# A change to a kernel

A Trainium2 kernel in Tile. Each change is traced through the code before it is run; then its result is given, and at the end why.

## The inputs

From the reference program:

~~~python
D_MODEL = 2048
BATCH = 1
SEQ = 256
DEPTH = 1
CHUNK = 64
PLE_DIM = 256
EPS = 1e-6
ATT_HEAD_DIM = 64
ATT_WIDTH = D_MODEL // 2
ATT_HEADS = ATT_WIDTH // ATT_HEAD_DIM
BAND_CHUNKS = 9
MAX_REL_DIST = 256
GLA_HEADS = 4
GLA_WIDTH = D_MODEL // 2
GLA_DV = GLA_WIDTH // GLA_HEADS
GLA_KEY_WIDTH = GLA_WIDTH // 2
GLA_DK = GLA_KEY_WIDTH // GLA_HEADS
GLA_GATE_RANK = 16
GLA_GATE_TAU = 16.0
MIX_WIDTH = ATT_WIDTH + GLA_WIDTH
IN_SPLITS = (ATT_WIDTH, ATT_WIDTH, ATT_WIDTH,
             GLA_KEY_WIDTH, GLA_KEY_WIDTH,
             GLA_WIDTH, GLA_WIDTH,
             GLA_GATE_RANK)
IN_PROJ_WIDTH = sum(IN_SPLITS)
D_FF = 5632
CONV_WIDTH = 3
HEAD_DIM = 128
ATTN_HEADS = 8
RET_HEADS = 8
ATTN_WIDTH = ATTN_HEADS * HEAD_DIM
RET_WIDTH = RET_HEADS * HEAD_DIM
MIX_WIDTH_2 = ATTN_WIDTH + RET_WIDTH
IN_COLS = 3 * ATTN_WIDTH + 4 * RET_WIDTH
D_FF_2 = -(-(8 * D_MODEL) // (3 * 256)) * 256
MOBA_BLOCK = 256
MOBA_TOPK = 3
MOBA_Q_CHUNK = 32
RET_CHUNK = 128
RMS_EPS = 1e-6
def setup_inputs(seed=0):
    out = dict(first_inputs(seed))
    for name, value in second_inputs(seed + 1).items():
        if name != "x":
            out[name + "_2"] = value
    return out
def setup_inputs(seed=0):
    import zlib
    import numpy as np
    out = dict(_drawn_inputs(seed))
    spreads = {}
    factors = {'b_ffn_conv': 3.295,
     'norm_ple_w': 5.771,
     'q_norm_2': 8.0,
     'k_norm_2': 8.0,
     'g_ret_2': 2.937,
     'g_ple_2': 22.1,
     'b_ple_gate_2': 200.0}
    for name, (base, spread) in spreads.items():
        noise = np.random.default_rng([zlib.crc32(name.encode()), seed]).standard_normal(out[name].shape)
        drawn = base * np.exp(spread * noise) if base else spread * noise
        out[name] = __import__('jax').numpy.asarray(drawn.astype(out[name].dtype))
    for name, factor in factors.items():
        out[name] = (out[name] * factor).astype(out[name].dtype)
    return out
~~~

## The kernel

This version passes the check below. Parts that the changes do not touch are left out, as marked.

~~~python
import numpy as np
import concourse.bass as bass
from concourse import mybir
F32 = mybir.dt.float32
F32R = mybir.dt.float32r
I32 = mybir.dt.int32
AF = mybir.ActivationFunctionType
ALU = mybir.AluOpType
PSUM = bass.MemoryType.PSUM
P = 128
T = 256
D = 2048
KT = D // P
FF = 5632
EPS = 1e-6
FMIN = float(np.finfo(np.float32).min)
NEG = -1e30
HALVES = ((0, 24), (24, 44))
def weight_plan():
    tiles = []
    def gemm(kts, chunks):
        for ch in chunks:
            for k in range(kts[0], kts[1], 2):
                tiles.append((k, ch))
    def cols(name, bounds):
        return [[(name, a, b)] for a, b in bounds]
    def even(name, lo, hi, step=512):
        return cols(name, [(c, c + step) for c in range(lo, hi, step)])
    full = (0, KT)
    gemm(full, even("w_in", 0, 2048))
    gemm(full, cols("w_in", [(2048, 2560), (2560, 2816)]))
    gemm(full, [[("w_in", 2816, 3072), ("w_in", 6144, 6160)]])
    gemm(full, even("w_in", 3072, 6144))
    gemm(full, even("w_out", 0, D))
    for a, b in HALVES:
        gemm(full, [[("w_ffn_up", c * 256, c * 256 + 256), ("w_ffn_up", FF + c * 256, FF + c * 256 + 256)]
                    for c in range(a // 2, b // 2)])
        gemm((a, b), even("w_ffn_down", 0, D))
    for c in range(4):
        gemm(full, even("w_ple_gate", c * 512, c * 512 + 512))
        gemm((0, 2), even("w_ple_proj", c * 512, c * 512 + 512))
    gemm(full, even("w_in_2", 0, 7168))
    gemm(full, even("w_o_2", 0, D))
    for a, b in HALVES:
        gemm(full, [[("w_gate_2", c * 256, c * 256 + 256), ("w_up_2", c * 256, c * 256 + 256)]
                    for c in range(a // 2, b // 2)])
        gemm((a, b), even("w_down_2", 0, D))
    for c in range(4):
        gemm(full, even("w_ple_gate_2", c * 512, c * 512 + 512))
        gemm((0, 2), even("w_ple_proj_2", c * 512, c * 512 + 512))
    return tiles
def plan_offsets(tiles):
    out, off = [], 0
    for k, ch in tiles:
        w = sum(b - a for _, a, b in ch)
        out.append((off, w))
        off += P * 2 * w
    return out, off
VEC = [
# ... lines 60 to 64 left out
VOFF = {}
# ... lines 66 to 69 left out
NV = _o
class Net:
    LOADS = 7
    HI = 4
    LO = 3
    def __init__(self, nc, tc, pools, ins, out):
        self.nc, self.tc = nc, tc
        self.sp, self.wp, self.ps = pools
        self.ins, self.out = ins, out
        self.plan = weight_plan()
        self.offs, _ = plan_offsets(self.plan)
        self.i = 0
        self.raw, self.H, self.L = {}, {}, {}
        self.ev, self.side = [], []
        self.done = set()
        self.nacc = 0
        self.forced = []
    def t(self, tag, shape, dt=F32, bufs=1, name=None):
        return self.sp.tile(shape, dt, tag=tag, name=name or tag, bufs=bufs)
    def psum(self, tag, bufs):
        return self.ps.tile([P, 512], F32, tag=tag, name=tag, bufs=bufs)
    def acc(self):
        return self.psum("acc", 4)
    def sc(self):
        return self.psum("sc", 2)
    def tr(self):
        return self.psum("tr", 1)
    def pv(self):
        return self.psum("pv", 1)
    def load(self, i):
        if i >= len(self.plan):
            return
        off, w = self.offs[i]
        r = self.wp.tile([P, 1024], F32, tag="raw", name="raw", bufs=4)
        self.nc.sync.dma_start(
            r[:, : 2 * w], self.ins["weights"][off : off + P * 2 * w].rearrange("(p f) -> p f", p=P))
        self.raw[i] = r
    def split_hi(self, i):
        if i >= len(self.plan):
            return
        w2 = 2 * self.offs[i][1]
        h = self.wp.tile([P, 1024], F32R, tag="wh", name="wh", bufs=5)
        self.nc.scalar.activation(h[:, :w2], self.raw[i][:, :w2], AF.Copy)
        self.H[i] = h
    def split_lo(self, i):
        if i >= len(self.plan):
            return
        w2 = 2 * self.offs[i][1]
        l = self.wp.tile([P, 1024], F32R, tag="wl", name="wl", bufs=4)
        self.nc.vector.tensor_sub(l[:, :w2], self.raw.pop(i)[:, :w2], self.H[i][:, :w2].bitcast(F32))
        self.L[i] = l
    def slot(self):
        i = self.i
        self.i += 1
        self.split_hi(i + self.HI)
        self.split_lo(i + self.LO)
        self.load(i + self.LOADS)
        self.tick()
        return self.H.pop(i), self.L.pop(i), self.offs[i][1]
    def step(self, q, j=0):
        g = q[j]
        try:
            next(g)
        except StopIteration:
            q.remove(g)
    def tick(self):
        if self.ev:
            self.step(self.ev)
        if self.side:
            self.step(self.side)
    def need(self, key):
        n = 0
        while key not in self.done:
            n += 1
            assert n < 10000 and (self.ev or self.side), key
            self.tick()
        if n:
            self.forced.append((self.i, key, n))
    def freeing(self, c, g):
        for v in g:
            if v:
                self.done.add(("acc", c))
            else:
                yield
        self.done.add(("acc", c))
    def wait(self, key):
        while key not in self.done:
            yield
    def begin_chunk(self):
        c = self.nacc
        self.nacc += 1
        if c >= 2:
            self.need(("acc", c - 2))
        return c, [self.acc(), self.acc()]
    def mm(self, out, lhsT, rhs, start, stop, **kw):
        self.nc.tensor.matmul(out, lhsT, rhs, start=start, stop=stop, skip_group_check=True, **kw)
    def prod_b(self, acts, acc, width=512):
        nk = len(acts)
        for kk in range(nk // 2):
            for j in range(2):
                if acts[2 * kk + j][2] is not None:
                    self.need(acts[2 * kk + j][2])
            H, L, w = self.slot()
            assert w == width
            for j in range(2):
                k = 2 * kk + j
                xh, xl, _ = acts[k]
                for b in range(width // P):
                    o = acc[b // 2][:, (b % 2) * T : (b % 2) * T + T]
                    sl = slice(j * w + b * P, j * w + b * P + P)
                    self.mm(o, H[:, sl], xh, k == 0 and b % 2 == 0, False)
                    self.mm(o, H[:, sl], xl, False, False)
                    self.mm(o, L[:, sl], xh, False, k == nk - 1)
    def prod_a(self, acts, acc, width=512):
        nk = len(acts)
        for kk in range(nk // 2):
# ... lines 186 to 190 left out
            for j in range(2):
                k = 2 * kk + j
                xh, xl, _ = acts[k]
                for t in range(2):
# ... lines 195 to 199 left out
                    self.mm(o, xl[:, ts], H[:, sl], False, k == nk - 1)
    def chunk(self, kind, acts, evict, width=512):
        c, acc = self.begin_chunk()
        (self.prod_a if kind == "A" else self.prod_b)(acts, acc, width)
        self.ev.append(self.freeing(c, evict(acc)))
    def v2(self, ap):
        return ap.rearrange("p (b t) -> p b t", b=2)
    def bc2(self, ap):
        return ap.unsqueeze(1).broadcast_to([P, 2, ap.shape[-1]])
    def col(self, name, j):
        o = VOFF[name] + j
        return self.vec[:, o : o + 1]
    def rsqrt(self, y, m, n):
        nc = self.nc
        sh = self.t("nsh", [P, 16], I32, bufs=2)[:, :n]
        tt = self.t("nt", [P, 16], F32, bufs=2)[:, :n]
        nc.vector.tensor_single_scalar(sh, m.bitcast(I32), 1, ALU.logical_shift_right)
        nc.vector.tensor_scalar(y.bitcast(I32), sh, -1.0, float(0x5F3759DF), ALU.mult, ALU.add)
        nc.vector.tensor_scalar(m, m, -0.5, None, ALU.mult)
        for _ in range(3):
            nc.vector.tensor_mul(tt, y, y)
            nc.vector.tensor_mul(tt, tt, m)
            nc.vector.scalar_tensor_tensor(y, tt, 1.5, y, ALU.add, ALU.mult)
    def hi(self, R, j, src, scale):
        self.nc.scalar.activation(R[:, j, 0, :], src, AF.Copy, scale=scale)
    def lo(self, R, j, src, scale):
        self.nc.vector.scalar_tensor_tensor(R[:, j, 1, :], src, scale, R[:, j, 0, :].bitcast(F32), ALU.mult, ALU.subtract)
    def square(self, src, sq, first):
        if first:
            self.nc.scalar.activation(sq, src, AF.Square)
            return None
        s = self.v2(self.t("tq", [P, 512], bufs=2))
        self.nc.scalar.activation(s, src, AF.Square)
        return s
    def square_add(self, sq, s):
        if s is not None:
            self.nc.vector.tensor_add(sq, sq, s)
    def new_sq(self, tag="sq"):
        return self.v2(self.t(tag, [P, 512], bufs=1))
    def region(self, n, name):
        return self.t(f"R{n}", [P, 8, 2, T], F32R, name=name)
    def acts_of(self, regions, n, key):
        return [(regions[k // 8][:, k % 8, 0, :], regions[k // 8][:, k % 8, 1, :], (key, k)) for k in range(n)]
    def fold(self, sq):
        self.nc.vector.tensor_add(sq[:, 0, :], sq[:, 0, :], sq[:, 1, :])
    def col_sums(self, sq, ss=None, o=0):
        ss = self.pv() if ss is None else ss
        for t in range(2):
            self.mm(ss[:, o + t * P : o + t * P + P], sq[:, 0, t * P : t * P + P], self.ones, o == 0 and t == 0, True)
        return ss[:, o : o + 2 * P : P]
    def spread(self, colv, dst):
        b = self.pv()
        for t in range(2):
            self.mm(b[:, t * P : t * P + P], colv[:, t : t + 1].broadcast_to([P, P]), self.ident, True, True)
        self.nc.scalar.activation(dst, b[:, :T], AF.Copy)
    def row_scale(self, sq, key):
        nc = self.nc
        rc = self.t("rc", [P, 2], bufs=2)
        rb = self.t("rb", [P, T], bufs=2)
        def run():
            self.fold(sq)
            yield
            ss = self.col_sums(sq)
            m = self.t("nm", [P, 16], bufs=2)[:, :2]
            nc.vector.tensor_scalar(m, ss, 1.0 / D, EPS, ALU.mult, ALU.add)
            self.rsqrt(rc, m, 2)
            yield
            yield
            self.spread(rc, rb)
            self.done.add(key)
            yield
        return rc, rb, run()
    def consts(self):
        nc, ins = self.nc, self.ins
        self.vec = self.t("vec", [P, NV])
        nc.scalar.dma_start(self.vec, ins["vec"])
        self.X = self.t("X", [P, KT, T])
        self.ident = self.t("ident", [P, P])
        self.ones = self.t("ones", [P, P])
        nc.gpsimd.memset(self.ones, 1.0)
    def late_consts(self):
        nc, ins = self.nc, self.ins
        nc.scalar.dma_start(self.ident, ins["ident"])
        self.gmask = self.t("gmask", [P, P], I32)
        nc.scalar.dma_start(self.gmask, ins["gmask"])
    def build(self):
        nc = self.nc
        self.consts()
        R = [self.region(0, "h0a"), self.region(1, "h0b")]
# ... lines 289 to 295 left out
        def first(q):
            for f in (self.hi, self.lo):
                for k in (2 * q, 2 * q + 1):
                    f(R[k // 8], k % 8, self.X[:, k, :], self.col("norm_mix_w", k))
            for k in (2 * q, 2 * q + 1):
                self.done.add(("h", k))
# ... lines 302 to 309 left out
        def rest():
            for q in range(2, 8):
                first(q)
                yield
            s = []
            for q in range(8):
                s.append(self.square(self.X[:, 2 * q : 2 * q + 2, :], sq, q == 0))
                if q % 2:
                    yield
                    while s:
                        self.square_add(sq, s.pop(0))
            yield from rs
            self.done.add("h_end")
        self.rc, self.rb, rs = self.row_scale(sq, "rs1")
        self.ev.append(rest())
        self.mix1(self.acts_of(R, KT, "h"))
        self.ffn(1)
        self.side.append(self.rope_tables())
        self.ple(1)
        self.mix2()
        self.ffn(2)
        self.ple(2)
        assert self.i == len(self.plan)
        while self.ev or self.side:
            self.tick()
    def mix1(self, acts):
        nc = self.nc
        rc, rb = self.rc, self.rb
        R3 = self.t("R3", [P, 2, 8, T], name="qk1")
        qT, kT = R3[:, 0], R3[:, 1]
        va = self.t("S8a", [P, 2, 1024], name="va")
        vg = self.t("S8b", [P, 2, 1024], name="vg")
        R4 = self.t("R4", [P, 4, 4, T], name="gla")
        gq, gk, ga, gz = (R4[:, i] for i in range(4))
        glr = self.t("glr", [P, 2, 16])
        def scaled_b(dst, scale):
            def ev(acc):
                yield from self.wait("rs1")
                for b in range(2):
                    nc.vector.scalar_tensor_tensor(
                        dst[:, 2 * b : 2 * b + 2, :], self.v2(acc[b]), scale, self.bc2(rb), ALU.mult, ALU.mult)
                    yield
            return ev
        def scaled_a(dst, c0, w, key=None, extra=None):
            def ev(acc):
                yield from self.wait("rs1")
                for t in range(2):
                    nc.scalar.activation(dst[:, t, c0 : c0 + w], acc[t][:, :w], AF.Copy, scale=rc[:, t : t + 1])
                    if extra is not None:
                        nc.vector.tensor_scalar(extra[:, t, :], acc[t][:, w : w + 16], rc[:, t : t + 1], None, ALU.mult)
                    yield
                if key:
                    self.done.add(key)
            return ev
        for c in range(2):
            self.chunk("B", acts, scaled_b(qT[:, 4 * c : 4 * c + 4], 0.125))
        for c in range(2):
            self.chunk("B", acts, scaled_b(kT[:, 4 * c : 4 * c + 4], 1.0))
        self.chunk("A", acts, scaled_a(va, 0, 512))
        self.chunk("A", acts, scaled_a(va, 512, 256), 256)
        self.chunk("A", acts, scaled_a(va, 768, 256, "va", glr), 272)
        Y0 = self.region(2, "y1a")
        side = self.att1(qT, kT, va, Y0)
        def start():
            yield from self.wait("va")
            yield from side
            self.done.add("att1")
        self.side.append(start())
        self.chunk("B", acts, scaled_b(gq, 128 ** -0.5))
        def evk(acc):
            yield from scaled_b(gk, 1.0)(acc)
            self.done.add("gk")
        self.chunk("B", acts, evk)
        self.chunk("A", acts, scaled_a(vg, 0, 512))
        self.chunk("A", acts, scaled_a(vg, 512, 512, "vg"))
        st = {}
        self.side.append(self.gla(gq, gk, ga, gz, glr, vg, st))
        def evr(c):
            def ev(acc):
                yield from self.wait(("go", 3))
                rg = ga.rearrange("p a t -> p (a t)").rearrange("p (a t) -> p a t", a=2)
                for t in range(2):
                    nc.scalar.activation(rg[:, t, :], acc[t], AF.Silu, scale=rc[:, t : t + 1])
                yield 1
                yield
                o, rs = st["o"], st["rs"]
                for h in range(2):
                    for t in range(2):
                        hh = 2 * c + h
                        seg = o[:, t, hh * 256 : hh * 256 + 256]
                        nc.vector.scalar_tensor_tensor(
                            seg, seg, rs[:, hh * 2 + t : hh * 2 + t + 1], rg[:, t, h * 256 : h * 256 + 256], ALU.mult, ALU.mult)
                yield
                yield
                if c == 0:
                    yield from self.wait("att1")
                    st["Y1"] = self.region(3, "y1b")
                pts = {}
                for h in range(3):
                    if h:
                        hh = 2 * c + h - 1
                        for b in range(2):
                            self.lo(st["Y1"], 2 * hh + b, pts[h - 1][:, b * T : b * T + T], self.col("gla_norm_w", b))
                            self.done.add(("y", 8 + 2 * hh + b))
                    if h < 2:
                        hh = 2 * c + h
                        pt = pts[h] = self.sc()
                        for b in range(2):
                            for t in range(2):
                                nc.tensor.transpose(pt[:, b * T + t * P : b * T + t * P + P],
                                                    o[:, t, hh * 256 + b * P : hh * 256 + b * P + P], self.ident)
                        for b in range(2):
                            self.hi(st["Y1"], 2 * hh + b, pt[:, b * T : b * T + T], self.col("gla_norm_w", b))
                        yield
            return ev
        self.chunk("A", acts, evr(0))
        self.chunk("A", acts, evr(1))
        acts_y = [(Y0[:, k, 0, :], Y0[:, k, 1, :], ("y", k)) for k in range(8)]
        c, acc = self.begin_chunk()
        self.need(("y", 8))
        acts_y += [(st["Y1"][:, k, 0, :], st["Y1"][:, k, 1, :], ("y", 8 + k)) for k in range(8)]
        self.out_proj(acts_y, c, acc, 0, (0, 1), "norm_ffn_w", "f1")
    def out_proj(self, acts, c0, acc0, r0, regs, wname, key):
        R = [self.region(r, f"{key}{r}") for r in regs]
        sq = self.new_sq()
        self.hR, self.hkey = R, key
        self.rc, self.rb, rs = self.row_scale(sq, (key, "rs"))
        for c in range(4):
            if c == 0:
                n, acc = c0, acc0
            else:
                n, acc = self.begin_chunk()
            self.prod_b(acts, acc)
            self.ev.append(self.ev_resid(n, acc, c, R, sq, wname, key, rs))
    def ev_resid(self, n, acc, c, R, sq, wname, key, rs):
        nc = self.nc
        for q in range(2):
            k0 = 4 * c + 2 * q
            x = self.X[:, k0 : k0 + 2, :]
            nc.vector.tensor_add(x, x, self.v2(acc[q]))
            if q == 1:
                self.done.add(("acc", n))
            for k in (k0, k0 + 1):
                self.hi(R[k // 8], k % 8, self.X[:, k, :], self.col(wname, k))
            s = self.square(x, sq, k0 == 0)
            yield
            for k in (k0, k0 + 1):
                self.lo(R[k // 8], k % 8, self.X[:, k, :], self.col(wname, k))
                self.done.add((key, k))
            self.square_add(sq, s)
            yield
        if c == 3:
            yield from rs
    def att1(self, qT, kT, va, Y0):
        nc = self.nc
        bias, Pm, PT, st = {}, {}, {}, {}
        late = []
        def fetch(g):
            if g < 8:
                b = self.t("aB", [P, 2, T], bufs=2)
                nc.gpsimd.dma_start(b, self.ins["bias"][:, 2 * g : 2 * g + 2, :])
                nc.gpsimd.memset(b[0:64, :, 192:256], FMIN)
                bias[g] = b
        def scores(h):
            if h % 2 == 0:
                fetch(h // 2 + 1)
            b = bias[h // 2][:, h % 2, :]
            hp, blk = slice((h % 2) * 64, (h % 2) * 64 + 64), h // 2
            s = self.sc()
            self.mm(s[:, 0:128], qT[hp, blk, 0:128], kT[hp, blk, 0:128], True, True)
            self.mm(s[:, 128:384], qT[hp, blk, 128:256], kT[hp, blk, :], True, True)
            late.append(self.softmax(h, s, [b[:, 128:256], b], FMIN, Pm))
        for g in range(1):
            fetch(g)
        for s in range(21):
            while late:
                late.pop(0)()
            if 2 <= s < 18:
                self.turn(s - 2, Pm, PT)
            if s < 16:
                scores(s)
            if 4 <= s < 20:
                h = s - 4
                if h % 2 == 0:
                    st["pv"] = self.pv()
                self.values(h, PT, va, st["pv"][(h % 2) * 64 : (h % 2) * 64 + 64], slice(h * 64, h * 64 + 64))
                if h % 2 == 1:
                    late.append(self.hilo_plain(Y0, h // 2, st["pv"][:, :T], "y"))
            yield
    def softmax(self, h, s, masks, floor, Pm, scale=(None, None)):
        nc = self.nc
        p = self.t("aP", [P, 384], bufs=2)
        st = self.t("ast", [P, 8], bufs=3)
# ... lines 503 to 510 left out
        for i, (a, b) in enumerate(segs):
            nc.scalar.activation(p[:, a:b], p[:, a:b], AF.Exp, bias=st[:, 2 + i : 3 + i],
                                 scale=1.0 if scale[i] is None else scale[i], accum_out=st[:, 4 + i : 5 + i])
        Pm[h] = p
        def rest():
            nc.vector.reciprocal(st[:, 6:8], st[:, 4:6])
            for i, (a, b) in enumerate(segs):
                nc.vector.tensor_scalar(p[:, a:b], p[:, a:b], st[:, 6 + i : 7 + i], None, ALU.mult)
        return rest
    def turn(self, h, Pm, PT):
        nc = self.nc
        p = Pm.pop(h)
        t = self.tr()
        for i in range(3):
            nc.tensor.transpose(t[:, i * P : i * P + P], p[:, i * P : i * P + P], self.ident)
        o = self.t("aT", [P, 384], bufs=2)
        nc.scalar.activation(o, t[:, :384], AF.Copy)
        PT[h] = o
    def values(self, h, PT, v, out, cols):
        p = PT.pop(h)
        self.mm(out[:, 0:T], v[:, 0, cols], p[:, 0:256], True, False)
        self.mm(out[:, P:T], v[:, 1, cols], p[:, 256:384], False, True)
    def hilo_plain(self, R, j, src, key):
        self.nc.scalar.activation(R[:, j, 0, :], src, AF.Copy)
        def rest():
            self.nc.vector.tensor_sub(R[:, j, 1, :], src, R[:, j, 0, :].bitcast(F32))
            self.done.add((key, j))
        return rest
    def gla(self, gq, gk, ga, gz, glr, vg, st):
        nc = self.nc
        flat = lambda a: a.rearrange("p a t -> p (a t)")
        zf, af, qf, kf = flat(gz), flat(ga), flat(gq), flat(gk)
        up16 = self.t("ty", [P, 512], bufs=3, name="up16")[0:16]
        nc.gpsimd.dma_start(up16, self.ins["up16"])
        reset = self.t("g4", [P, 1024], name="greset")
        nc.gpsimd.memset(reset, 1.0)
        nc.gpsimd.memset(reset.rearrange("p (c t) -> p c t", t=64)[:, :, 0:1], 0.0)
        pt = self.tr()
        for t in range(2):
            nc.tensor.transpose(pt[0:16, t * P : t * P + P], glr[:, t, :], self.ident)
        glT = self.t("ty", [P, 512], bufs=3, name="glT")[0:16, :T]
        nc.scalar.activation(glT, pt[0:16, :T], AF.Copy)
        yield
        yield
        for g in range(2):
            z = self.sc()
            for b in range(2):
                j = 2 * g + b
                self.mm(z[:, b * T : b * T + T], up16[:, j * P : j * P + P], glT, True, True)
                nc.vector.tensor_scalar(gz[:, j, :], z[:, b * T : b * T + T], self.col("b_gla_gate", j), None, ALU.add)
        yield
        nc.scalar.activation(af, zf, AF.Abs)
# ... lines 563 to 568 left out
        yield
        ge = self.t("g4", [P, 1024], name="ge")
        dec = self.t("gdec", [P, 16])
        ch = lambda a: a.rearrange("p (c t) -> p c t", t=64)
        nc.scalar.activation(ge, af, AF.Exp, scale=1.0 / 16)
        yield from self.wait("gk")
        nc.vector.tensor_mul(qf, qf, ge)
        nc.vector.tensor_copy(dec.unsqueeze(2), ch(ge)[:, :, 63:64])
        yield
        nc.vector.tensor_sub(ch(zf), ch(af)[:, :, 63:64].broadcast_to([P, 16, 64]), ch(af))
        nc.scalar.activation(ge, af, AF.Exp, scale=-1.0 / 16)
        nc.scalar.activation(zf, zf, AF.Exp, scale=1.0 / 16)
        yield
        nc.vector.tensor_mul(ge, ge, kf)
        yield
        nc.vector.tensor_mul(zf, zf, kf)
        yield
        kinv = ge.rearrange("p (a t) -> p a t", a=4)
        yield from self.wait("vg")
        o = self.t("S8a", [P, 2, 1024], name="go")
        ss = self.t("gss", [P, 8])
        rs = self.t("grs", [P, 8])
        st["o"], st["rs"] = o, rs
        ams, kes, Ss = {}, {}, {}
        def first(h):
            if h % 2 == 0:
                ams["t"] = self.t("tU", [P, 2, T + 2], bufs=2, name="gAm")[:, :, :T]
                nc.gpsimd.memset(ams["t"], 0.0)
            am = ams[h] = self.v2(ams["t"][:, h % 2, :])
            kt = self.tr()
            at = self.sc()
            for t in range(2):
                ts = slice(t * P, t * P + P)
                nc.tensor.transpose(kt[:, ts], gz[:, h, ts], self.ident)
                self.mm(at[:, ts], kinv[:, h, ts], gq[:, h, ts], True, True)
            ke = kes[h] = self.t("ty", [P, 512], bufs=3, name="gke")[:, :T]
            nc.scalar.activation(ke, kt[:, :T], AF.Copy)
            nc.vector.copy_predicated(am, self.bc2(self.gmask), self.v2(at[:, :T]))
        def second(h):
# ... lines 608 to 610 left out
            S = Ss[h] = self.t("gS", [P, 3, T])
# ... lines 612 to 649 left out
    def ffn(self, blk):
        nc = self.nc
        hk = self.hkey
        acts = self.acts_of(self.hR, KT, hk)
        regs = (2, 3, 4) if blk == 1 else (0, 1, 4)
        hn = (0, 1) if blk == 1 else (2, 3)
        rb, rskey = self.rb, (hk, "rs")
        key = f"p{blk}"
        for half, (a, b) in enumerate(HALVES):
            G = [self.region(r, f"g{blk}{half}{r}") for r in regs]
# ... lines 660 to 664 left out
            if half:
                R = [self.region(r, f"hp{r}") for r in hn]
# ... lines 667 to 676 left out
    def ev_add(self, n, acc, c):
        for q in range(2):
            x = self.X[:, 4 * c + 2 * q : 4 * c + 2 * q + 2, :]
            self.nc.vector.tensor_add(x, x, self.v2(acc[q]))
            yield
        self.done.add(("acc", n))
    def put_g(self, G, gk, j, src):
        nc = self.nc
        R = G[j // 8]
        hi, lo = R[:, j % 8 : j % 8 + 2, 0, :], R[:, j % 8 : j % 8 + 2, 1, :]
        nc.scalar.activation(hi, src, AF.Copy)
        yield
        nc.vector.tensor_sub(lo, src, hi.bitcast(F32))
        self.done.add((gk, j))
        self.done.add((gk, j + 1))
        yield
    def ev_glu1(self, c, cl, G, gk, rb, rskey):
        nc = self.nc
        def ev(acc):
            yield from self.wait(rskey)
            us, ys = [], []
            for q in range(2):
                u = self.t("tU", [P, 2, T + 2], bufs=2)
                nc.gpsimd.memset(u[:, :, 0:2], 0.0)
                nc.vector.tensor_mul(u[:, :, 2 : T + 2], self.v2(acc[q]), self.bc2(rb))
                y = self.v2(self.t("ty", [P, 512], bufs=3))
                for b in range(2):
                    j = q * 44 + 2 * c + b
                    nc.scalar.activation(y[:, b, :], u[:, b, 0:T], AF.Identity, scale=self.col("cw0", j), bias=self.col("b_ffn_conv", j))
                us.append(u)
                ys.append(y)
                yield
            yield 1
            for q in range(2):
                u, y = us[q], ys[q]
                for b in range(2):
                    j = q * 44 + 2 * c + b
                    nc.vector.scalar_tensor_tensor(y[:, b, :], u[:, b, 1 : T + 1], self.col("cw1", j), y[:, b, :], ALU.mult, ALU.add)
                for b in range(2):
                    j = q * 44 + 2 * c + b
                    nc.vector.scalar_tensor_tensor(y[:, b, :], u[:, b, 2 : T + 2], self.col("cw2", j), y[:, b, :], ALU.mult, ALU.add)
                if q == 0:
                    nc.scalar.activation(y, y, AF.Gelu_apprx_tanh)
                yield
            nc.vector.tensor_mul(ys[1], ys[0], ys[1])
            yield from self.put_g(G, gk, 2 * cl, ys[1])
        return ev
    def ev_glu2(self, c, cl, G, gk, rb, rskey):
        nc = self.nc
        def ev(acc):
            yield from self.wait(rskey)
            g = self.v2(self.t("ty", [P, 512], bufs=3))
            nc.vector.tensor_mul(g, self.v2(acc[0]), self.bc2(rb))
            s = self.v2(self.t("ty", [P, 512], bufs=3))
            nc.scalar.activation(g, g, AF.Silu)
            nc.vector.tensor_mul(s, self.v2(acc[1]), self.bc2(rb))
            yield 1
            yield
            nc.vector.tensor_mul(s, s, g)
            yield from self.put_g(G, gk, 2 * cl, s)
        return ev
    def ple(self, blk):
        nc = self.nc
        hk = self.hkey
        acts = self.acts_of(self.hR, KT, hk)
# ... lines 742 to 753 left out
        for c in range(4):
# ... lines 755 to 757 left out
            def gate(acc=acc, sig=sig, c=c):
                yield from self.wait(rskey)
                for q in range(2):
                    s = self.v2(self.t("ty", [P, 512], bufs=3))
                    nc.vector.tensor_mul(s, self.v2(acc[q]), self.bc2(rb))
                    if blk == 1:
                        nc.scalar.activation(s, s, AF.Sigmoid)
                    else:
                        for b in range(2):
                            nc.scalar.activation(s[:, b, :], s[:, b, :], AF.Sigmoid, bias=self.col("b_ple_gate_2", 4 * c + 2 * q + b))
                    sig.append(s)
# ... lines 769 to 771 left out
            def both(acc=acc, sig=sig, c=c, pj=pj, n=n, gate=gate):
                yield from gate()
                self.done.add(("acc", n))
                yield
                yield from self.wait(("pj", blk, c))
                yield from self.ev_ple(blk, c, pj, sig, ex)
                self.done.add(("ple", blk, c))
# ... lines 779 to 824 left out
    def mix2(self):
        nc, ins = self.nc, self.ins
        ex = self.ex
        acts = self.acts_of(ex["R"], KT, "m2")
# ... lines 829 to 837 left out
        def prep():
            yield from self.wait(("ple", 1, 3))
            rc = sc["c"] = self.t("rc", [P, 2], bufs=2, name="rc2")
            rb = self.t("rb", [P, T], bufs=2, name="rb2")
# ... lines 842 to 879 left out
        def ev_norm(c, which):
            def ev(acc):
                yield from self.wait("rs2")
                zs, sqs = [], []
                ss = self.t("rss", [P, 2, 4])
                zs, w = [], None
                for t in range(2):
                    a4 = acc[t].rearrange("p (h d) -> p h d", h=4)
                    sq = self.t("tq", [P, 512], bufs=2)
                    sqs.append(sq)
                    nc.scalar.activation(sq, acc[t], AF.Square)
                    if t:
                        nc.vector.tensor_add(zs[0], zs[0], w)
                    z = self.t("ty", [P, 512], bufs=3).rearrange("p (h d) -> p h d", h=4)
                    w = self.t("ty", [P, 512], bufs=3).rearrange("p (h d) -> p h d", h=4)
                    zs.append(z)
                    cs = tabs[:, 2 * which, t, :].unsqueeze(1).broadcast_to([P, 4, P])
                    nc.vector.tensor_mul(z, a4, cs)
                    for h in range(2):
                        a, b = slice(h * 64, h * 64 + 64), slice(64 - h * 64, 128 - h * 64)
                        sn = tabs[:, 2 * which + 1, t, a].unsqueeze(1).broadcast_to([P, 4, 64])
                        nc.vector.tensor_mul(w[:, :, a], a4[:, :, b], sn)
                    yield
                yield 1
                nc.vector.tensor_add(zs[1], zs[1], w)
                for t in range(2):
                    nc.vector.tensor_reduce(ss[:, t, :], sqs[t].rearrange("p (h d) -> p h d", h=4), mybir.AxisListType.X, ALU.add)
                for t in range(2):
                    nc.vector.tensor_scalar(ss[:, t, :], ss[:, t, :], r2[:, t : t + 1], EPS, ALU.mult, ALU.add)
                yield
                rs = self.t("rsk", [P, 2, 4])
                flat = lambda a: a.rearrange("p a b -> p (a b)")
                self.rsqrt(flat(rs), flat(ss), 8)
                for t in range(2):
                    dst = rsq[:, t, 4 * c : 4 * c + 4] if which == 0 else rs[:, t, :]
                    nc.vector.tensor_scalar(dst, rs[:, t, :], sc["c"][:, t : t + 1], 128 ** -0.5 if which == 0 else 1.0, ALU.mult, ALU.mult)
                yield
                for t in range(2):
                    if which:
                        nc.vector.tensor_mul(zs[t], zs[t], rs[:, t, :].unsqueeze(2).broadcast_to([P, 4, P]))
                yield
                yield
                for t in range(2):
                    pt = self.sc()
                    for h in range(4):
                        nc.tensor.transpose(pt[:, h * P : h * P + P], zs[t][:, h, :], self.ident)
                    nc.scalar.activation(R1[:, which, 4 * c : 4 * c + 4, t * P : t * P + P],
                                         pt.rearrange("p (h d) -> p h d", h=4), AF.Copy)
                    yield
            return ev
        def ev_a(dst, c0, key=None):
            def ev(acc):
                yield from self.wait("rs2")
                for t in range(2):
                    nc.scalar.activation(dst[:, t, c0 : c0 + 512], acc[t], AF.Copy, scale=sc["c"][:, t : t + 1])
                    yield
                if key:
                    self.done.add(key)
            return ev
        def ev_rope(c, which):
            def ev(acc):
                yield from self.wait("tabR")
                for q in range(2):
                    a2 = self.v2(acc[q])
                    z = R4[:, which, 4 * c + 2 * q : 4 * c + 2 * q + 2, :]
                    w = self.v2(self.t("ty", [P, 512], bufs=3))
                    nc.vector.tensor_mul(z, a2, self.bc2(tr_[:, 0, :]))
                    for h in range(2):
                        a, b = slice(h * 64, h * 64 + 64), slice(64 - h * 64, 128 - h * 64)
                        nc.vector.tensor_mul(w[a], a2[b], tr_[b, 1, :].unsqueeze(1).broadcast_to([64, 2, T]))
                    yield
                    nc.vector.tensor_add(z, z, w)
                    yield
# ... lines 953 to 955 left out
        for c in range(2):
            self.chunk("A", acts, ev_norm(c, 1))
        av = self.t("S8a", [P, 2, 1024], name="av")
        self.chunk("A", acts, ev_a(av, 0))
        self.chunk("A", acts, ev_a(av, 512, "av"))
        Y0 = self.region(0, "y2a")
        def att():
            yield from self.wait("av")
            yield from self.att2(R1, av, rsq, mask, Y0)
            self.done.add("att2")
        self.side.append(att())
        for c in range(2):
            self.chunk("B", acts, ev_rope(c, 0))
        for c in range(2):
            self.chunk("B", acts, ev_rope(c, 1))
        rv = self.t("S8b", [P, 2, 1024], name="rv")
        self.chunk("A", acts, ev_a(rv, 0))
        self.chunk("A", acts, ev_a(rv, 512, "rv"))
        st = {}
        def ret():
            yield from self.wait("rv")
            yield from self.ret2(R4, rv, st)
        self.side.append(ret())
        def evg(c):
            def ev(acc):
                if c == 0:
                    yield from self.wait("att2")
                rg = self.t("g4", [P, 2, 512], name="rg")
                for t in range(2):
                    nc.scalar.activation(rg[:, t, :], acc[t], AF.Silu, scale=sc["c"][:, t : t + 1])
                yield 1
                yield
                yield from self.wait(("ro", c))
                o, rs = st["o"], st["rs"]
                for h in range(4):
                    hh = 4 * c + h
                    for t in range(2):
                        seg = o[:, t, hh * P : hh * P + P]
                        nc.vector.scalar_tensor_tensor(seg, seg, rs[:, hh * 2 + t : hh * 2 + t + 1],
                                                       rg[:, t, h * P : h * P + P], ALU.mult, ALU.mult)
                    if h % 2:
                        yield
                if c == 0:
                    st["Y1"] = self.region(1, "y2b")
                yield
                pts = {}
                for g in range(3):
                    if g:
                        for h in range(2):
                            hh = 4 * c + 2 * g - 2 + h
                            self.lo(st["Y1"], hh, pts[g - 1][:, h * T : h * T + T], self.col("g_ret_2", hh))
                            self.done.add(("z", 8 + hh))
                    if g < 2:
                        pt = pts[g] = self.sc()
                        for h in range(2):
                            hh = 4 * c + 2 * g + h
                            for t in range(2):
                                nc.tensor.transpose(pt[:, h * T + t * P : h * T + t * P + P], o[:, t, hh * P : hh * P + P], self.ident)
                        for h in range(2):
                            hh = 4 * c + 2 * g + h
                            self.hi(st["Y1"], hh, pt[:, h * T : h * T + T], self.col("g_ret_2", hh))
                        yield
            return ev
        self.chunk("A", acts, evg(0))
        self.chunk("A", acts, evg(1))
        acts_y = [(Y0[:, k, 0, :], Y0[:, k, 1, :], ("z", k)) for k in range(8)]
        c, acc = self.begin_chunk()
        self.need(("z", 8))
        self.need("x2")
        acts_y += [(st["Y1"][:, k, 0, :], st["Y1"][:, k, 1, :], ("z", 8 + k)) for k in range(8)]
        self.out_proj(acts_y, c, acc, 0, (2, 3), "g_ffn_2", "f2")
    def att2(self, R1, av, rsq, mask, Y0):
        Pm, PT, late = {}, {}, []
        for s in range(13):
            while late:
                late.pop(0)()
            if 2 <= s < 10:
                self.turn(s - 2, Pm, PT)
            if s < 8:
                q, k = R1[:, 0, s], R1[:, 1, s]
                x = self.sc()
                self.mm(x[:, 0:128], q[:, 0:128], k[:, 0:128], True, True)
                self.mm(x[:, 128:384], q[:, 128:256], k[:, :], True, True)
                late.append(self.softmax(s, x, [mask[:, 128:256], mask], NEG, Pm,
                                         (rsq[:, 0, s : s + 1], rsq[:, 1, s : s + 1])))
            if 4 <= s < 12:
                h = s - 4
                o = self.pv()
                self.values(h, PT, av, o, slice(h * P, h * P + P))
                late.append(self.hilo_plain(Y0, h, o[:, :T], "z"))
            yield
    def ret2(self, R4, rv, st):
        nc = self.nc
        o = self.t("S8a", [P, 2, 1024], name="ro")
        ss = self.t("gss2", [P, 16])
        rs = self.t("grs2", [P, 16])
# ... lines 1052 to 1054 left out
        def fetch(h):
            if h < 8:
                dks[h] = self.t("dk", [P, 384], bufs=2)
                nc.gpsimd.dma_start(dks[h], self.ins["decay"][:, h, :])
        fetch(0)
        def decayed(h):
            fetch(h + 1)
            dk = dks.pop(h)
            q, k = R4[:, 0, h], R4[:, 1, h]
            s = self.sc()
            self.mm(s[:, 0:256], k[:, 0:128], q[:, :], True, True)
            self.mm(s[:, 256:384], k[:, 128:256], q[:, 128:256], True, True)
            d = self.t("aP", [P, 384], bufs=2, name="sT")
            nc.vector.tensor_mul(d, s[:, :384], dk)
            sT[h] = d
# ... lines 1070 to 1095 left out
def tables():
# ... lines 1097 to 1100 left out
    def cs(inv):
        ang = (pos[:, None] * inv[None, :]).astype(np.float64)
        return np.cos(ang).astype(f), np.sin(ang).astype(f)
    ca, sa = cs(inv_a)
    C = np.concatenate([ca, ca], 1)
    S = np.concatenate([-sa, sa], 1)
# ... lines 1107 to 1129 left out
    for (k, ch), (off, w) in zip(plan, offs):
# ... lines 1131 to 1135 left out
    src = {k: g[k].reshape(-1) for k in (
        "norm_mix_w", "norm_ffn_w", "norm_ple_w", "final_norm_w", "g_mix_2", "g_ffn_2", "g_ple_2",
        "b_ple_gate_2", "b_ffn_conv", "b_gla_gate", "gla_norm_w", "g_ret_2")}
# ... lines 1139 to 1144 left out
    def up(a, n):
        return a.T.reshape(n, P, a.shape[0]).transpose(1, 0, 2)
# ... lines 1147 to 1154 left out
def body(nc, tc, ins, out):
    with tc.tile_pool(name="sp", bufs=1) as sp, tc.tile_pool(name="wp", bufs=1) as wp, \
            tc.tile_pool(name="ps", bufs=1, space=PSUM) as ps:
        with tc.manual_schedule():
            net = Net(nc, tc, (sp, wp, ps), ins, out)
            net.build()
    return net
def kernel(**inputs):
# ... lines 1163 to 1167 left out
    ins = {n: nc.dram_tensor(n, a.shape, mybir.dt.from_np(a.dtype), kind="ExternalInput").ap() for n, a in arrays.items()}
    out = nc.dram_tensor("out", (P, KT, T), F32, kind="ExternalOutput").ap()
# ... lines 1170 to 1175 left out
~~~

## The check

Each version is built for the chip and then run in the instruction-level simulator with its race detector on. The run must end, and the outputs must be finite and agree with the reference within bounds. A version can fail by a data race, a semaphore race, a deadlock, NaN or inf, wrong values, a read of memory that it has not written, or a refusal by the build. The simulator fills memory that was never written with NaN and refuses most reads of bytes that still belong to an earlier tile. Tile gives a tile its slot at its first write; tiles of one tag take their slots in the order in which the code first writes them, while other ready work may be reordered; a deadlock over slots is found when the kernel is built. The race detector takes semaphore waits and drains, with what follows from them, as order. Queue order serves between TensorE's matmuls and transposes, except in the row-tile case below; on another engine it does not order a compute instruction's write after an earlier compute instruction's read, whatever the distance. It also counts as data races, when nothing orders them, two engines on one PSUM bank and 32-partition quadrant, reads included; two matmuls from different row tiles of one tiling mode into one bank and quadrant; and two Pool instructions in which different Q7 cores both read or both write the same 16 partitions, the cores being counted from each operand's start partition. A wait on an engine's compute instruction covers its earlier compute instructions. Most reads of SBUF or PSUM bytes last written under another tensor's name are refused, padding included.

## Change 1, to the kernel above

~~~diff
--- before.py
+++ after.py
@@ -15,6 +15,7 @@
 EPS = 1e-6
 FMIN = float(np.finfo(np.float32).min)
 NEG = -1e30
+MIX_ORDER = (0, 1, 2, 3, 8, 9, 10, 11, 4, 5, 6, 7, 12, 13, 14, 15)
 HALVES = ((0, 24), (24, 44))
 def weight_plan():
     tiles = []
@@ -27,11 +28,14 @@
     def even(name, lo, hi, step=512):
         return cols(name, [(c, c + step) for c in range(lo, hi, step)])
     full = (0, KT)
-    gemm(full, even("w_in", 0, 2048))
-    gemm(full, cols("w_in", [(2048, 2560), (2560, 2816)]))
-    gemm(full, [[("w_in", 2816, 3072), ("w_in", 6144, 6160)]])
-    gemm(full, even("w_in", 3072, 6144))
-    gemm(full, even("w_out", 0, D))
+    gemm(full, cols("w_in", [(4096, 4608), (4608, 4864)]))
+    gemm(full, [[("w_in", 4864, 5120), ("w_in", 6144, 6160)]])
+    gemm(full, even("w_in", 3072, 4096))
+    gemm(full, even("w_in", 0, 3072))
+    gemm(full, even("w_in", 5120, 6144))
+    for ch in even("w_out", 0, D):
+        for k in MIX_ORDER[::2]:
+            tiles.append((k, ch))
     for a, b in HALVES:
         gemm(full, [[("w_ffn_up", c * 256, c * 256 + 256), ("w_ffn_up", FF + c * 256, FF + c * 256 + 256)]
                     for c in range(a // 2, b // 2)])
@@ -337,7 +341,6 @@
         rc, rb = self.rc, self.rb
         R3 = self.t("R3", [P, 2, 8, T], name="qk1")
         qT, kT = R3[:, 0], R3[:, 1]
-        va = self.t("S8a", [P, 2, 1024], name="va")
         vg = self.t("S8b", [P, 2, 1024], name="vg")
         R4 = self.t("R4", [P, 4, 4, T], name="gla")
         gq, gk, ga, gz = (R4[:, i] for i in range(4))
@@ -361,33 +364,34 @@
                 if key:
                     self.done.add(key)
             return ev
+        def evk(acc):
+            yield from scaled_b(gk, 1.0)(acc)
+            self.done.add("gk")
+        self.chunk("A", acts, scaled_a(vg, 0, 512))
+        self.chunk("A", acts, scaled_a(vg, 512, 256), 256)
+        self.chunk("A", acts, scaled_a(vg, 768, 256, "vg", glr), 272)
+        st = {}
+        self.side.append(self.gla(gq, gk, ga, gz, glr, vg, st))
+        self.chunk("B", acts, scaled_b(gq, 128 ** -0.5))
+        self.chunk("B", acts, evk)
         for c in range(2):
             self.chunk("B", acts, scaled_b(qT[:, 4 * c : 4 * c + 4], 0.125))
         for c in range(2):
             self.chunk("B", acts, scaled_b(kT[:, 4 * c : 4 * c + 4], 1.0))
+        self.need(("go", 3))
+        va = self.t("S8b", [P, 2, 1024], name="va")
+        Y0 = self.region(2, "y1a")
+        Y1 = self.region(4, "y1b")
         self.chunk("A", acts, scaled_a(va, 0, 512))
-        self.chunk("A", acts, scaled_a(va, 512, 256), 256)
-        self.chunk("A", acts, scaled_a(va, 768, 256, "va", glr), 272)
-        Y0 = self.region(2, "y1a")
+        self.chunk("A", acts, scaled_a(va, 512, 512, "va"))
         side = self.att1(qT, kT, va, Y0)
         def start():
             yield from self.wait("va")
             yield from side
-            self.done.add("att1")
         self.side.append(start())
-        self.chunk("B", acts, scaled_b(gq, 128 ** -0.5))
-        def evk(acc):
-            yield from scaled_b(gk, 1.0)(acc)
-            self.done.add("gk")
-        self.chunk("B", acts, evk)
-        self.chunk("A", acts, scaled_a(vg, 0, 512))
-        self.chunk("A", acts, scaled_a(vg, 512, 512, "vg"))
-        st = {}
-        self.side.append(self.gla(gq, gk, ga, gz, glr, vg, st))
         def evr(c):
             def ev(acc):
-                yield from self.wait(("go", 3))
-                rg = ga.rearrange("p a t -> p (a t)").rearrange("p (a t) -> p a t", a=2)
+                rg = self.t("g4", [P, 2, 512], name="rg")
                 for t in range(2):
                     nc.scalar.activation(rg[:, t, :], acc[t], AF.Silu, scale=rc[:, t : t + 1])
                 yield 1
@@ -401,15 +405,12 @@
                             seg, seg, rs[:, hh * 2 + t : hh * 2 + t + 1], rg[:, t, h * 256 : h * 256 + 256], ALU.mult, ALU.mult)
                 yield
                 yield
-                if c == 0:
-                    yield from self.wait("att1")
-                    st["Y1"] = self.region(3, "y1b")
                 pts = {}
                 for h in range(3):
                     if h:
                         hh = 2 * c + h - 1
                         for b in range(2):
-                            self.lo(st["Y1"], 2 * hh + b, pts[h - 1][:, b * T : b * T + T], self.col("gla_norm_w", b))
+                            self.lo(Y1, 2 * hh + b, pts[h - 1][:, b * T : b * T + T], self.col("gla_norm_w", b))
                             self.done.add(("y", 8 + 2 * hh + b))
                     if h < 2:
                         hh = 2 * c + h
@@ -419,26 +420,20 @@
                                 nc.tensor.transpose(pt[:, b * T + t * P : b * T + t * P + P],
                                                     o[:, t, hh * 256 + b * P : hh * 256 + b * P + P], self.ident)
                         for b in range(2):
-                            self.hi(st["Y1"], 2 * hh + b, pt[:, b * T : b * T + T], self.col("gla_norm_w", b))
+                            self.hi(Y1, 2 * hh + b, pt[:, b * T : b * T + T], self.col("gla_norm_w", b))
                         yield
             return ev
         self.chunk("A", acts, evr(0))
         self.chunk("A", acts, evr(1))
-        acts_y = [(Y0[:, k, 0, :], Y0[:, k, 1, :], ("y", k)) for k in range(8)]
-        c, acc = self.begin_chunk()
-        self.need(("y", 8))
-        acts_y += [(st["Y1"][:, k, 0, :], st["Y1"][:, k, 1, :], ("y", 8 + k)) for k in range(8)]
-        self.out_proj(acts_y, c, acc, 0, (0, 1), "norm_ffn_w", "f1")
-    def out_proj(self, acts, c0, acc0, r0, regs, wname, key):
+        acts_y = self.acts_of([Y0, Y1], KT, "y")
+        self.out_proj([acts_y[k] for k in MIX_ORDER], (0, 1), "norm_ffn_w", "f1")
+    def out_proj(self, acts, regs, wname, key):
         R = [self.region(r, f"{key}{r}") for r in regs]
         sq = self.new_sq()
         self.hR, self.hkey = R, key
         self.rc, self.rb, rs = self.row_scale(sq, (key, "rs"))
         for c in range(4):
-            if c == 0:
-                n, acc = c0, acc0
-            else:
-                n, acc = self.begin_chunk()
+            n, acc = self.begin_chunk()
             self.prod_b(acts, acc)
             self.ev.append(self.ev_resid(n, acc, c, R, sq, wname, key, rs))
     def ev_resid(self, n, acc, c, R, sq, wname, key, rs):
@@ -531,9 +526,12 @@
         self.mm(out[:, 0:T], v[:, 0, cols], p[:, 0:256], True, False)
         self.mm(out[:, P:T], v[:, 1, cols], p[:, 256:384], False, True)
     def hilo_plain(self, R, j, src, key):
-        self.nc.scalar.activation(R[:, j, 0, :], src, AF.Copy)
+        nc = self.nc
+        raw = self.t("tU", [P, 2, T + 2], bufs=2, name="aV")[:, 0, :T]
+        nc.scalar.activation(raw, src, AF.Copy)
+        nc.scalar.activation(R[:, j, 0, :], raw, AF.Copy)
         def rest():
-            self.nc.vector.tensor_sub(R[:, j, 1, :], src, R[:, j, 0, :].bitcast(F32))
+            nc.vector.tensor_sub(R[:, j, 1, :], raw, R[:, j, 0, :].bitcast(F32))
             self.done.add((key, j))
         return rest
     def gla(self, gq, gk, ga, gz, glr, vg, st):
@@ -978,8 +976,6 @@
         self.side.append(ret())
         def evg(c):
             def ev(acc):
-                if c == 0:
-                    yield from self.wait("att2")
                 rg = self.t("g4", [P, 2, 512], name="rg")
                 for t in range(2):
                     nc.scalar.activation(rg[:, t, :], acc[t], AF.Silu, scale=sc["c"][:, t : t + 1])
@@ -995,15 +991,13 @@
                                                        rg[:, t, h * P : h * P + P], ALU.mult, ALU.mult)
                     if h % 2:
                         yield
-                if c == 0:
-                    st["Y1"] = self.region(1, "y2b")
                 yield
                 pts = {}
                 for g in range(3):
                     if g:
                         for h in range(2):
                             hh = 4 * c + 2 * g - 2 + h
-                            self.lo(st["Y1"], hh, pts[g - 1][:, h * T : h * T + T], self.col("g_ret_2", hh))
+                            self.lo(Y1, hh, pts[g - 1][:, h * T : h * T + T], self.col("g_ret_2", hh))
                             self.done.add(("z", 8 + hh))
                     if g < 2:
                         pt = pts[g] = self.sc()
@@ -1013,17 +1007,15 @@
                                 nc.tensor.transpose(pt[:, h * T + t * P : h * T + t * P + P], o[:, t, hh * P : hh * P + P], self.ident)
                         for h in range(2):
                             hh = 4 * c + 2 * g + h
-                            self.hi(st["Y1"], hh, pt[:, h * T : h * T + T], self.col("g_ret_2", hh))
+                            self.hi(Y1, hh, pt[:, h * T : h * T + T], self.col("g_ret_2", hh))
                         yield
             return ev
+        self.need("att2")
+        Y1 = self.region(1, "y2b")
         self.chunk("A", acts, evg(0))
         self.chunk("A", acts, evg(1))
-        acts_y = [(Y0[:, k, 0, :], Y0[:, k, 1, :], ("z", k)) for k in range(8)]
-        c, acc = self.begin_chunk()
-        self.need(("z", 8))
         self.need("x2")
-        acts_y += [(st["Y1"][:, k, 0, :], st["Y1"][:, k, 1, :], ("z", 8 + k)) for k in range(8)]
-        self.out_proj(acts_y, c, acc, 0, (2, 3), "g_ffn_2", "f2")
+        self.out_proj(self.acts_of([Y0, Y1], KT, "z"), (2, 3), "g_ffn_2", "f2")
     def att2(self, R1, av, rsq, mask, Y0):
         Pm, PT, late = {}, {}, []
         for s in range(13):
~~~

### Trace

1. The diff in order, without judgement.
   - It adds `MIX_ORDER`, a permutation of 16 row tiles.
   - `weight_plan`: the `w_in` order becomes gla v with the low-rank columns, then gla q and k, att q, k and v, then the gla gate. `w_out` rows go in `MIX_ORDER[::2]`.
   - `mix1`: the early `va` on `S8a` is removed.
   - `mix1`: the vg chunks come first (512, 256, 272, the last with `glr`). `gla` joins `side` right after them, then gq, gk, q and k. `need(("go", 3))` follows, then `va` on tag `S8b`, Y0 on `R2` and Y1 on `R4`.
   - `evr`: `rg` is a tile of `g4` instead of `ga`. The waits on `("go", 3)` and `att1` go.
   - `out_proj` takes its own chunk, with acts permuted.
   - `hilo_plain` adds an SBUF `raw` tile of tag `tU` (bufs 2).
   - `mix2`: the `att2` wait becomes `need("att2")`, and Y1 (`R1`) is made outside `evg`.

2. Do the columns match their consumers? The splits put q at 0, k at 1024, v at 2048, gla q at 3072, gla k at 3584, gla v at 4096, gate at 5120 and rank at 6144.
   - New plan widths are 512, 256, 256+16=272, 512, 512, then six of 512 for q, k and v, and two for the gate.
   - Calls: vg 512, 256, 272; gq; gk; q twice; k twice; va twice; evr twice. That is 13 chunks against 13 plan entries, and each width is equal.

3. Does the permuted `w_out` agree with the acts?
   - `MIX_ORDER[::2]` is 0, 2, 8, 10, 4, 6, 12, 14, each tile holding rows k and k+1.
   - The acts in order are (0,1), (2,3), (8,9), (10,11), (4,5) and so on. Trip kk=2 takes acts 8 and 9 against tile 8; the last takes 14 and 15.
   - `start` tests the position `k == 0`, so the first matmul still opens the bank. This agrees.

4. `S8b` has one buffer shared by vg and va. Could va be written while vg is still read? `self.need(("go", 3))` precedes both va chunks. The passing version let its gate path rely on that key before overwriting `ga` and reading `o`. The line that sets the key is left out, so the last vg read is not visible. `S8a` now holds `go` first, with no va before it.

5. Y1 on tag `R4` replaces the `gla` tile of 4·4·256 = 4096 words; the region is 8·2·256 = 4096 words, the same size. Its first write is in `evr`, many ticks after the `need`. `rg` on `g4` is 1024 words, replacing `ge`. Evictions run one at a time, since `tick` steps `ev[0]`, so `evr(1)` starts its `rg` only after `evr(0)` has ended and there is no slot cycle between the two.

6. Now the start of `gla`, which moved most. It is a bare generator on `side`, with no `start()` wrapper. Its first step, before any yield, reads `glr`: `for t in range(2): nc.tensor.transpose(pt[0:16, t * P : t * P + P], glr[:, t, :], self.ident)`. Who writes `glr` before it?
   - The only writer is `scaled_a(vg, 768, 256, "vg", glr)`: `nc.vector.tensor_scalar(extra[:, t, :], ...)`, one t per step, with a `yield` after each.
   - That generator enters `ev` at the end of the third chunk. `self.side.append(self.gla(...))` is the next action apart from `st = {}`, with no tick between.

7. Run by hand. Chunks 0, 1 and 2 are vg.
   - Before chunk 2, `begin_chunk` needs `("acc", 0)`, so `rs1` is set and the first eviction is done. Chunk 2 has 8 slots and thus 8 ticks, enough for chunk 1's eviction of two yields.
   - At the end of chunk 2, `ev` = [eviction of chunk 2] and `side` = [gla].
   - Chunk 3 (gq): `need(("acc", 1))` is already met. Slot 0 ticks. `ev`: the wait on `rs1` passes, t=0 writes `vg[:, 0, 768:1024]` and `glr[:, 0, :]`, then it yields.
   - `side`, same tick: gla issues the up16 DMA and memsets, then transposes `glr[:, 0, :]` and `glr[:, 1, :]`.
   - `glr[:, 1, :]` is written only by the next tick's `ev` step.

8. Could an older entry hold gla back?
   - In `ev`, an older entry makes it worse: then neither half of `glr` is written.
   - In `side`, the printed build appends only `rope_tables`, after `ffn(1)`. Part of `build` is left out, so an entry there is unseen and not assumed. The old `start()` of att1, which kept gla behind a long queue, now comes after gla.

9. Could the scheduler repair the order? Dependencies follow the order of the trace: a read traced before a write becomes a write-after-read edge, so the t=1 write waits for the transpose. The body is also in `manual_schedule`. The transpose therefore reads 16 words per partition that nothing wrote. Tag `glr` has only this tile, so those bytes are fresh and hold the NaN fill.
   - In the passing version gla followed two B and two A chunks and the whole of att1 on `side`, so `glr` was complete. No line replaces that order.

10. What follows the read: `glT` columns 128 to 255 would carry NaN into `z`, `gz` and the decay. That is downstream of the unwritten read.

11. The remaining places, briefly.
    - `hilo_plain`: ScalarE copies PSUM to `raw`, then `raw` to R. Both are legal, and `rest()` reads `raw` one step later. With two `tU` buffers and at most one allocation per step, the slots turn over. At att1, gla's `gAm` tiles come before the `need`.
    - `mix2`: att joins `side` before ret and its `av` key comes from `ev`, so it progresses and `need("att2")` is met. Y1 on `R1` is first written after that. `R1` inside `mix2` is defined in left-out lines, yet the old wait on `att2` covered the same point.
    - `acts_of([Y0, Y1], KT, "z")` yields keys ("z", 0..15), the same as before.

12. Weighing. The column order, the `w_out` permutation and the `rg` and `hilo_plain` tiles hold, and no fault shows in the other slots, `S8b` and `R4` resting partly on left-out lines. The early start of `gla` is a certain fault on the printed order: the second half of `glr` is transposed before its only write. The forecast is a refusal for reading memory never written, with NaN as the nearest alternative name for the same event.

Verdict before the run: it reads memory that it has not written, or goes out of bounds (chance of passing: 6 in 100).

### Result

The version produced NaN or inf.

~~~text
NonfiniteError: tr_655 has 2048 nan elements, 50%
~~~

## Trying a fix

Steps 6 to 9 found this fault. The message fits the gla transpose into `pt[0:16]`: 16 partitions by 256 columns are 4096 elements, and `glr[:, 1, :]` supplies 16 by 128 = 2048 of them, the reported 50%. The transposes must follow key `"vg"`, set after both `glr` writes.

~~~diff
--- before.py
+++ after.py
@@ -544,4 +544,5 @@
         nc.gpsimd.memset(reset, 1.0)
         nc.gpsimd.memset(reset.rearrange("p (c t) -> p c t", t=64)[:, :, 0:1], 0.0)
+        yield from self.wait("vg")
         pt = self.tr()
         for t in range(2):
~~~

The third vg eviction adds `"vg"` only after both `glr` halves are traced, so both transposes then depend on real writes. That eviction waits only on `rs1` and runs from `ev`, so the wait on `side` cannot close a cycle, and it takes no new tile. The later wait on `"vg"` becomes immediate. The remaining risk is a second fault in the moved `S8b`, `R4` or `g4` slots, which partly rest on left-out lines. Chance of passing: 87 in 100.

The patched version passed the check.

The pass confirms the missing order, and the patch cures it: both `glr` writes are traced before either transpose (not run on a chip). It keeps the whole change and the early `up16` load and memsets, and gives up only the two ticks by which the transposes start later. The older `yield from self.wait("vg")` before `go` is now redundant and could go. The forecast's risk in `S8b`, `R4` and `g4` did not show under this check.

## Why change 1 failed

Tile takes its dependencies from the order in which the code traces the accesses. A write traced after a read is made to wait for that read and cannot supply it, and the simulator's NaN fill, a rule of the check, shows what was read.

In the passing kernel `gla` had no wait of its own before the `glr` read. It stood behind the attention generator on `side`, whose `start()` waits for `"va"`, the key that the eviction writing `glr` set last.

A chip would be harmed too (not run): by the code, the gates of tokens 128 to 255 would come from whatever bytes lay there.

The trace in hindsight. The forecast was right about the cause but named the wrong form of failure. Steps 6 and 7 decided it: the eviction yields after t=0 and `gla` runs in the same tick.

Step 12 is false in "a refusal for reading memory never written": the unwritten bytes were read as the NaN fill, and the run reported NaN, which the step kept only as an alternative.

The result settles step 8's doubt about an unseen older entry: none held `gla` back until `glr` was complete. Steps 4 and 8 rested partly on left-out lines. The patched version shows no fault under this check in the slots of steps 4, 5 and 11.

To carry over. When a change moves a cooperatively stepped generator closer to its producer, check for each tile it reads that the code has traced the writes the read needs before it. A wait on a key set after those writes secures this, and so does a place in the queue behind work that already waits for such a key.
